# A change to a kernel

A Trainium2 kernel in raw Bass. Each change is traced through the code before it is run; then its result is given, and at the end why.

## The inputs

From the reference program:

~~~python
D_MODEL = 1024
BATCH = 1
SEQ = 2048
DEPTH = 2
N_A_LAYERS = DEPTH // 2
N_B_LAYERS = DEPTH - N_A_LAYERS
ALPHA = (2.0 * DEPTH) ** 0.25
BETA = (8.0 * DEPTH) ** -0.25
LN_EPS = 1e-5
A_HEADS = 4
A_DQK = D_MODEL // 8
A_DV = D_MODEL // 4
A_CHUNK = 64
A_PROJ = 2 * A_HEADS * A_DQK + 2 * A_HEADS * A_DV + 2 * A_HEADS
A_NORM_EPS = 1e-6
B_WINDOWS = (128, 512, 2048)
B_DILATIONS = (1, 4, 16)
B_GROUPS = 3
B_HEADS = 8
B_HEAD_DIM = 64
B_WIDTH = B_HEADS * B_HEAD_DIM
ROPE_THETA = 10000.0
MOE_GROUPS = 4
MOE_EXPERTS_PER_GROUP = 8
MOE_EXPERTS = MOE_GROUPS * MOE_EXPERTS_PER_GROUP
MOE_TOPK = 2
MOE_HIDDEN = D_MODEL // 4
MOE_BLOCK = 128
kernel_name = "yoco_mlstm_dilated_hmoe_deepnorm_adaln"
_drawn_inputs = setup_inputs
def setup_inputs(seed: int = 0) -> dict:
    key = jax.random.key(seed)
    ks = jax.random.split(key, 24)
    f32 = jnp.float32
    d = D_MODEL
    nrm = lambda k, shp: jax.random.normal(k, shp, f32)
    x = nrm(ks[0], (BATCH, SEQ, d))
    c = nrm(ks[1], (BATCH, d))
    offs = jax.random.randint(ks[2], (BATCH, 1), 0, 1024, dtype=jnp.int32)
    positions = (offs + jnp.arange(SEQ, dtype=jnp.int32)[None, :]).astype(jnp.int32)
    ada_w = nrm(ks[3], (DEPTH, d, 6 * d)) * (0.1 * d ** -0.5)
    ada_b = nrm(ks[4], (DEPTH, 6 * d)) * 0.01
    ln_g = 1.0 + 0.02 * nrm(ks[5], (DEPTH, 2, d))
    ln_b = 0.02 * nrm(ks[6], (DEPTH, 2, d))
    a_w_in = nrm(ks[7], (N_A_LAYERS, d, A_PROJ)) * d ** -0.5
    i_bias = 0.1 * nrm(ks[8], (N_A_LAYERS, A_HEADS))
    f_bias = jnp.linspace(3.0, 6.0, A_HEADS, dtype=f32)[None, :] + 0.1 * nrm(ks[9], (N_A_LAYERS, A_HEADS))
    a_b_gate = jnp.concatenate([i_bias, f_bias], axis=-1)
    a_norm_g = 1.0 + 0.02 * nrm(ks[10], (N_A_LAYERS, A_HEADS * A_DV))
    a_w_out = nrm(ks[11], (N_A_LAYERS, A_HEADS * A_DV, d)) * ((A_HEADS * A_DV) ** -0.5 * BETA)
    b_w_kv = nrm(ks[12], (d, 2 * B_GROUPS * B_WIDTH)) * d ** -0.5
    b_w_q = nrm(ks[13], (N_B_LAYERS, d, B_GROUPS * B_WIDTH)) * d ** -0.5
    b_w_o = nrm(ks[14], (N_B_LAYERS, B_WIDTH, d)) * (B_WIDTH ** -0.5 * BETA)
    moe_w_r1 = nrm(ks[15], (DEPTH, d, MOE_GROUPS)) * d ** -0.5
    moe_b_r1 = 0.01 * nrm(ks[16], (DEPTH, MOE_GROUPS))
    moe_w_r2 = nrm(ks[17], (DEPTH, d, MOE_EXPERTS)) * d ** -0.5
    moe_b_r2 = 0.01 * nrm(ks[18], (DEPTH, MOE_EXPERTS))
    moe_w_gate = nrm(ks[19], (DEPTH, MOE_EXPERTS, d, MOE_HIDDEN)) * d ** -0.5
    moe_w_up = nrm(ks[20], (DEPTH, MOE_EXPERTS, d, MOE_HIDDEN)) * d ** -0.5
    moe_w_down = nrm(ks[21], (DEPTH, MOE_EXPERTS, MOE_HIDDEN, d)) * (MOE_HIDDEN ** -0.5 * BETA)
    return {"x": x, "c": c, "positions": positions, "ada_w": ada_w, "ada_b": ada_b,
            "ln_g": ln_g, "ln_b": ln_b, "a_w_in": a_w_in, "a_b_gate": a_b_gate, "a_norm_g": a_norm_g,
            "a_w_out": a_w_out, "b_w_kv": b_w_kv, "b_w_q": b_w_q, "b_w_o": b_w_o,
            "moe_w_r1": moe_w_r1, "moe_b_r1": moe_b_r1, "moe_w_r2": moe_w_r2, "moe_b_r2": moe_b_r2,
            "moe_w_gate": moe_w_gate, "moe_w_up": moe_w_up, "moe_w_down": moe_w_down}
def setup_inputs(seed=0):
    import zlib
    import numpy as np
    out = dict(_drawn_inputs(seed))
    spreads = {}
    factors = {'ada_b': 3.64, 'a_norm_g': 18.5, 'moe_b_r1': 8.0, 'moe_b_r2': 6.613}
    for name, (base, spread) in spreads.items():
        noise = np.random.default_rng([zlib.crc32(name.encode()), seed]).standard_normal(out[name].shape)
        drawn = base * np.exp(spread * noise) if base else spread * noise
        out[name] = __import__('jax').numpy.asarray(drawn.astype(out[name].dtype))
    for name, factor in factors.items():
        out[name] = (out[name] * factor).astype(out[name].dtype)
    return out
~~~

## The kernel

This version passes the check below. Parts that the changes do not touch are left out, as marked.

~~~python
from contextlib import ExitStack
import numpy as np
import concourse.bass as bass
from concourse import mybir
F32 = mybir.dt.float32
F32R = mybir.dt.float32r
I32 = mybir.dt.int32
U32 = mybir.dt.uint32
ALU = mybir.AluOpType
ACT = mybir.ActivationFunctionType
AX_X = mybir.AxisListType.X
ds = bass.ds
P = 128
D = 1024
S = 2048
DEPTH = 2
NT = S // P
KD = D // P
ALPHA = (2.0 * DEPTH) ** 0.25
LN_EPS = 1e-5
AH, DQK, DV = 4, D // 8, D // 4
# ... lines 22 to 24 left out
WINDOWS, DILATIONS = (128, 512, 2048), (1, 4, 16)
assert all(w // dil == P for w, dil in zip(WINDOWS, DILATIONS))
G, BH, DH = 3, 8, 64
# ... lines 28 to 34 stand in the diff
HID = D // 4
NB = (2 * S + NE * (P - 1)) // P
NBP = 64
MACRO = 512
CH = 512
# ... lines 40 to 61 left out
def settle(eng, waited):
    eng.sem_inc(waited, 1)
def wait_from(eng, sem, count):
    if not (isinstance(count, int) and count <= 0):
        eng.wait_ge(sem, count)
def skewed(eng, stages):
    most, least = max(lead for _, lead in stages), min(lead for _, lead in stages)
    first = 2 - least + (least % 2)
# ... lines 70 to 81 left out
class Phase:
    def __init__(self, nc, name):
        self.nc, self.name, self.stack, self.sems = nc, name, ExitStack(), []
    def sb(self, name, shape, dtype=F32):
        return self.stack.enter_context(self.nc.sbuf_tensor(f"{self.name}_{name}", shape, dtype))
    def ps(self, name, shape, dtype=F32):
        return self.stack.enter_context(self.nc.psum_tensor(f"{self.name}_{name}", shape, dtype))
    def sem(self, name):
        s = self.stack.enter_context(self.nc.semaphore(f"{self.name}_{name}"))
        self.sems.append(s.num)
        return s
# ... lines 93 to 104 left out
class RopeTables:
    def __init__(self, nc, d, ph):
        HH = DH // 2
        self.nc, self.d = nc, d
        self.pos, self.posf = ph.sb("pos", [P, NT], I32), ph.sb("posf", [P, NT])
        self.freq = ph.sb("freq", [P, HH])
        self.ang = ph.sb("ang", [P, NT, HH])
        self.turns = ph.sb("turns", [P, 2, NT, HH])
        self.cs = ph.sb("cs", [P, 2, NT, HH])
        self.p_in, self.r_ready, self.cs_ready, self.cs_stored = ph.sem("p_in"), ph.sem("r_ready"), ph.sem("cs_ready"), ph.sem("cs_stored")
    def load(self, sp):
        d = self.d
        sp.dma_start(self.pos[:, :], d["positions"].rearrange("b (c p) -> p (b c)", p=P), allow_slow_non_contiguous=True).then_inc(self.p_in, 16)
        sp.dma_start(self.freq[:, :], d["consts"][:, C_FREQ:C_FREQ + DH // 2]).then_inc(self.p_in, 16)
# ... lines 119 to 149 left out
def modulation(nc, d):
    NCH = 6 * D // CH
    WB, KP = 4, KD // 2
    with Phase(nc, "mod") as ph:
# ... lines 154 to 158 left out
        part = ph.sb("part", [P, 2, CH])
        row = ph.sb("row", [1, 2, CH])
        acc = [ph.ps(f"acc{j}", [P, CH]) for j in range(2)]
        c_in, cond_ready, part_ready = ph.sem("c_in"), ph.sem("cond_ready"), ph.sem("part_ready")
        w_in = [ph.sem(f"w_in{j}") for j in range(WB)]
        acc_ready, row_ready = ph.sem("acc_ready"), ph.sem("row_ready")
        stored, waited = [ph.sem(f"stored{j}") for j in range(2)], ph.sem("waited")
        w_dram = d["ada_w"][0].rearrange("(p k) n -> p k n", k=KD)
        tables = RopeTables(nc, d, ph)
        def chunks(eng, step):
# ... lines 169 to 234 left out
def project_qk(nc, d):
    NM = S // MACRO
    NGT = 2 * AH
    WC = 2 * QK + NGT
    RING = AH
    with Phase(nc, "pqk") as ph:
        wst = ph.sb("wst", [P, KD, WC])
        ws = ph.sb("ws", [P, 2, KD, WC], F32R)
        bias = ph.sb("bias", [NGT, 1])
# ... lines 244 to 247 left out
        mm = [ph.ps(f"mm{i}", [P, MACRO]) for i in range(RING)]
# ... lines 249 to 251 left out
        b_in, st_q, st_k, st_g, waited = (ph.sem(s) for s in ("b_in", "st_q", "st_k", "st_g", "waited"))
        WK = 2
# ... lines 254 to 272 left out
                def store(m, j):
                    tok = ds(m * MACRO, MACRO)
                    sp.wait_ge(q_ev, AH * m + AH)
                    settle(sp, waited)
                    sp.dma_start(d["qkT"][0:AH, :, tok].rearrange("h p t -> p h t"), out[:, 0:AH, :]).then_inc(st_q, 16)
                    sp.wait_ge(k_ev, AH * m + AH)
                    settle(sp, waited)
                    sp.dma_start(d["qkT"][AH:2 * AH, :, tok].rearrange("h p t -> p h t"), out[:, AH:2 * AH, :]).then_inc(st_k, 16)
                    sp.wait_ge(g_ev, m + 1)
                    settle(sp, waited)
                    sp.dma_start(d["gates"].rearrange("g h t -> (g h) t")[:, tok], gates[:, :]).then_inc(st_g, 16)
# ... lines 284 to 313 left out
                def load(m):
                    act.dma_start(full[:, :, :], d["hT"][:, :, ds(m * MACRO, MACRO)].rearrange("k p t -> p k t")).then_inc(h_in, 16)
# ... lines 316 to 368 left out
        t0 = ph.sb("t0", [AH, S])
# ... lines 370 to 378 left out
        ident = ph.sb("ident", [P, P])
# ... lines 380 to 384 left out
        g_in, c_in, out_done = ph.sem("g_in"), ph.sem("c_in"), ph.sem("out_done")
# ... lines 386 to 461 left out
def mlstm(nc, d):
    with Phase(nc, "ml") as ph:
        q = ph.sb("q", [P, 2, AH, P])
        kT = ph.sb("kT", [P, 2, AH, P])
# ... lines 466 to 474 left out
        ident = ph.sb("ident", [P, P])
# ... lines 476 to 494 left out
        c_in, k_ready = ph.sem("c_in"), ph.sem("k_ready")
# ... lines 496 to 498 left out
        stored = [ph.sem(f"stored{j}") for j in range(2)]
        scores_ready, dwin_ready, dw_ready, iw_ready, kw_ready = (ph.sem(x) for x in ("scores_ready", "dwin_ready", "dw_ready", "iw_ready", "kw_ready"))
        sc_ready, num_ready, upd_ready, state_ready = (ph.sem(x) for x in ("sc_ready", "num_ready", "upd_ready", "state_ready"))
        rden_ready, ht_ready, hn_ready, ng_done, y_ready, waited = (ph.sem(x) for x in ("rden_ready", "ht_ready", "hn_ready", "ng_done", "y_ready", "waited"))
        cq_ready, v_ready, std_ready = ph.sem("cq_ready"), ph.sem("v_ready"), ph.sem("std_ready")
        with nc.Block() as block:
# ... lines 505 to 520 left out
                def store(c, j):
                    sp.wait_ge(y_ready, c + 1)
                    settle(sp, waited)
                    sp.dma_start(d["y"][ds(c * P, P), :], y[:, j, :]).then_inc(stored[j], 16)
# ... lines 525 to 538 left out
                def scores(c, j):
                    wait_from(pe, sc_ready, c)
                    wait_from(pe, iw_ready, c)
                    wait_from(pe, kw_ready, c)
                    pe.wait_ge(qk_in[j], 16 * (c - j) + 32)
                    for h in range(AH):
                        ins = nc.tensor.matmul(bR[:, h, :], sel[:, h, :], rowbm[:, ds(c * P, P)], start=True, stop=True)
                    for h in range(AH):
                        nc.tensor.transpose(bK[:, h, :], kT[:, j, h, :], ident[:, :])
                    for h in range(AH):
                        ins = nc.tensor.matmul(bS[:, h, :], kT[:, j, h, :], q[:, j, h, :], start=True, stop=True)
                    ins.then_inc(scores_ready, 1)
# ... lines 551 to 596 left out
            def _(dve):
# ... lines 598 to 619 left out
                def weigh(c, j):
                    dve.wait_ge(dw_ready, c + 1)
                    nc.vector.tensor_tensor(sc[:, j, :, :], bS[:, :, :], dw[:, :, :], ALU.mult).then_inc(sc_ready, 1)
# ... lines 623 to 647 left out
                def gate(c, j):
# ... lines 649 to 665 left out
def after_mixer(nc, d, l):
    K = KD if l == 0 else BW // P
    W = K * P
    name = f"am{l}"
    with Phase(nc, name) as ph:
# ... lines 671 to 674 left out
        ident = ph.sb("ident", [P, P])
        cols = ph.sb("cols", [P, 2, KD])
# ... lines 677 to 687 left out
        nb = ph.sb("nb", [P, 2, 1])
        lg = ph.sb("lg", [P, 2, NR])
        if l:
            o = ph.sb("o", [P, 2, G, HP * OW])
            coef = ph.sb("coef", [P, 2, G, BH])
            cd = ph.sb("cd", [P, G, BH])
# ... lines 694 to 704 left out
        pieces = [(slice(k, k + 2), slice(half * CH, (half + 1) * CH)) for half in range(2) for k in range(0, K, 2)]
# ... lines 706 to 713 left out
        with nc.Block() as block:
# ... lines 715 to 795 left out
            def _(act):
                def weights_hi(some):
                    for n in some:
                        rows, cut = pieces[n]
# ... lines 800 to 818 left out
                def normalise(c, j):
                    act.wait_ge(nb_ready, c + 1)
                    nc.scalar.activation(z[:, j, :], z[:, j, :], ACT.Identity, bias=nb[:, j, 0:1], scale=std[:, j, 2:3]).then_inc(xn_ready, 1)
                def modulate(c, j):
                    act.wait_ge(xtp_ready, c + 1)
                    wait_from(act, lg_acc, c)
                    for k in range(KD):
                        ins = nc.scalar.activation(hT[:, k, :], xtp[k // 4][:, k % 4, :], ACT.Identity,
                                                   bias=cols[:, 0, k:k + 1], scale=cols[:, 1, k:k + 1])
# ... lines 828 to 830 left out
            def _(dve):
                dve.wait_ge(c_in, 16 * 10)
                nc.vector.tensor_scalar(cols[:, 1, :], cols[:, 1, :], 1.0, None, ALU.add).then_inc(cols_ready, 1)
                nc.vector.tensor_scalar(gain[:, :], gain[:, :], 1.0, None, ALU.add)
                def weights_lo(some):
                    for n in some:
                        rows, cut = pieces[n]
                        dve.wait_ge(whi_ready, n + 1)
                        nc.vector.tensor_tensor(ws[:, 1, rows, cut], w[:, rows, cut], ws[:, 0, rows, cut], ALU.subtract).then_inc(wlo_ready, 1)
                def rest_of_weights(c, j):
                    if isinstance(c, int) and c == 0:
                        weights_lo(range(HALF, 2 * HALF))
# ... lines 843 to 849 stand in the diff
                    dve.drain()
                    for g in range(G):
                        ins = nc.vector.tensor_tensor(coef[:, j, g, :], mx[:, :], m[:, g, :], ALU.subtract)
                    ins.then_inc(e_in, 1)
# ... lines 854 to 860 stand in the diff
                    nc.vector.tensor_tensor(dn[:, :], dn[:, :], cd[:, 2, :], ALU.add)
                    dve.drain()
                    nc.vector.reciprocal(dn[:, :], dn[:, :])
                    dve.drain()
                    nc.vector.tensor_tensor(coef[:, j, :, :], coef[:, j, :, :], dn[:, :].rearrange("p (o h) -> p o h", o=1).to_broadcast([P, G, BH]), ALU.mult)
                    dve.drain()
                    wait_from(dve, y_ready, c)
                    for g in range(G):
                        ins = nc.vector.tensor_tensor(og[:, g, :].rearrange("p (h e) -> p h e", e=DH), v[:, g, :, 0:DH],
                                                      coef[:, j, g, :].rearrange("p (h o) -> p h o", o=1).to_broadcast([P, BH, DH]), ALU.mult)
# ... lines 871 to 892 left out
                def scale(c, j):
# ... lines 894 to 921 left out
def route(nc, d, l):
    with Phase(nc, f"rt{l}") as ph:
# ... lines 924 to 926 left out
        before = ph.sb("before", [P, P])
        ones = ph.sb("ones", [P, P])
        tokf = ph.sb("tokf", [P, NT])
        rows = ph.sb("rows", [P, P])
# ... lines 931 to 950 left out
        both = ph.sb("both", [P, NT, NE])
# ... lines 952 to 965 left out
        in_sem, e_in, e_out, d_in, d_out = (ph.sem(s) for s in ("in", "e_in", "e_out", "d_in", "d_out"))
# ... lines 967 to 1101 left out
        ident = ph.sb("ident", [P, P])
        cols = ph.sb("cols", [P, 2, KD])
# ... lines 1104 to 1125 left out
        wd_in, stored = ([ph.sem(f"{n}{j}") for j in range(2)] for n in ("wd_in", "stored"))
# ... lines 1127 to 1243 left out
                def store(b, j):
                    act.wait_ge(acc_ready, b + 2)
                    act.wait_ge(stored[j], 8 * (b - j) + 16)
                    nc.scalar.activation(y[:, j, CH:D], acc[1][:, :], ACT.Copy).then_inc(y_act, 1)
                    act.wait_ge(y_act, b + 2)
                    act.wait_ge(y_dve, b + 2)
                    settle(act, waited)
                    act.dma_start(d["ybuf"][ds(b * P, P), :], y[:, j, :]).then_inc(stored[j], 16)
# ... lines 1252 to 1282 left out
                def output(b, j):
                    dve.wait_ge(acc_ready, b + 2)
                    dve.wait_ge(stored[j], 8 * (b - j) + 16)
                    nc.vector.tensor_copy(y[:, j, 0:CH], acc[0][:, :]).then_inc(y_dve, 1)
# ... lines 1287 to 1315 left out
class LaterModulation:
    CW = 6 * D // NT
    def __init__(self, nc, d, ph):
        self.nc, self.d, CW = nc, d, self.CW
        self.c, self.cond, self.ones = ph.sb("m_c", [P, KD]), ph.sb("m_cond", [P, KD]), ph.sb("m_ones", [P, 1])
        self.w, self.b = ph.sb("m_w", [P, 2, KD, CW]), ph.sb("m_b", [1, 6 * D])
        self.part, self.row = ph.sb("m_part", [P, 2, CW]), ph.sb("m_row", [1, 2, CW])
        self.acc = ph.ps("m_acc", [P, CW])
        self.m_in, self.m_cond_ready, self.part_ready, self.row_ready, self.acc_ready, self.m_waited = (
            ph.sem(s) for s in ("m_in", "m_cond_ready", "m_part_ready", "m_row_ready", "m_acc_ready", "m_waited"))
        self.w_in, self.row_st = ([ph.sem(f"m_{n}{j}") for j in range(2)] for n in ("w_in", "row_st"))
# ... lines 1327 to 1329 left out
    def sync_stages(self, sp):
        CW, w_dram = self.CW, self.d["ada_w"][1].rearrange("(p k) n -> p k n", k=KD)
        def load(c, j):
            wait_from(sp, self.part_ready, c - 1)
            settle(sp, self.m_waited)
            sp.dma_start(self.w[:, j, :, :], w_dram[:, :, ds(c * CW, CW)]).then_inc(self.w_in[j], 16)
        def store(c, j):
            sp.wait_ge(self.row_ready, c + 1)
            settle(sp, self.m_waited)
            sp.dma_start(self.d["mod"][1:2, ds(c * CW, CW)], self.row[:, j, :]).then_inc(self.row_st[j], 16)
# ... lines 1340 to 1372 left out
class Combine:
    def __init__(self, nc, d, l, ph, lead=0, x2_used=None):
# ... lines 1375 to 1386 left out
        self.nb = ph.sb("nb", [P, 2, 1])
        self.cb_in, self.y0_ready, self.z_ready, self.v_ready, self.std_ready, self.nb_ready, self.xn_ready, self.xg_ready, self.x2_ready = (
            ph.sem(s) for s in ("cb_in", "y0_ready", "z_ready", "v_ready", "std_ready", "nb_ready", "xn_ready", "xg_ready", "x2_ready"))
        self.gained, self.y_used, self.waited = ph.sem("gained"), ph.sem("y_used"), ph.sem("cb_waited")
        self.x1_in, self.stored = ([ph.sem(f"{n}{j}") for j in range(2)] for n in ("x1_in", "stored"))
# ... lines 1392 to 1397 left out
    def sync_stages(self, sp):
        def load(c, j):
            wait_from(sp, self.z_ready, c - 1)
            settle(sp, self.waited)
            sp.dma_start(self.x1[:, j, :], self.d["x1"][ds(c * P, P), :]).then_inc(self.x1_in[j], 16)
        def store(c, j):
            sp.wait_ge(self.x2_ready, c + 1)
            settle(sp, self.waited)
            sp.dma_start(self.out[ds(c * P, P), :], self.x2[:, j, :]).then_inc(self.stored[j], 16)
# ... lines 1407 to 1448 left out
    def vector_stages(self, dve):
# ... lines 1450 to 1468 left out
        def scale(c, j):
# ... lines 1470 to 1499 left out
def project(nc, d, which):
    first_layer = which == "vo"
    turned_in = which in ("v", "q")
    fused, roped_out, modulated = which == "k", which in ("k", "q"), which in ("vo", "q")
    HH = DH // 2
    NBK = 2 * AH * DV // CH if first_layer else G
    WC = NBK * CH
    with Phase(nc, f"p{which}") as ph:
        ws = ph.sb("ws", [P, 2, KD, WC], F32R)
        WR, WK = 3, 2
        wst = ph.sb("wst", [P, WR, WK, CH])
        ident = ph.sb("ident", [P, P])
        hT = ph.sb("hT", [P, 2, 2, KD, P], F32R)
        tp = [ph.ps(f"tp{i}", [P, 4, P]) for i in range(2)]
        mm = [ph.ps(f"mm{i}", [P, CH]) for i in range(NBK)]
        (c_in, cols_ready, whi_ready, wlo_ready, tp_ready, full_ready, hi_ready, lo_ready, mm_ready, ev, roped_ready, rt_ready, rT_ready, csb_ready, waited) = (
            ph.sem(s) for s in ("c_in", "cols_ready", "whi_ready", "wlo_ready", "tp_ready", "full_ready", "hi_ready", "lo_ready", "mm_ready", "ev",
                                "roped_ready", "rt_ready", "rT_ready", "csb_ready", "waited"))
        x_in, st = ([ph.sem(f"{n}{j}") for j in range(2)] for n in ("x_in", "st"))
        w_in = [ph.sem(f"w_in{j}") for j in range(WR)]
        if modulated:
            cols = ph.sb("cols", [P, 2, KD])
        if modulated or fused:
            full = ph.sb("full", [P, KD, P])
        if roped_out:
            cs = ph.sb("cs", [P, 2, NT, HH])
            csb = ph.sb("csb", [P, 2, HH])
            part = ph.sb("part", [P, 4, G, BH, HH])
            roped = ph.sb("roped", [P, G, BH, 2, HH])
# ... lines 1529 to 1535 stand in the diff
        x_dram = d["x"][0] if first_layer else d.get("x2")
# ... lines 1537 to 1543 stand in the diff
        pieces = [(slice(k, k + WK), slice(g * CH, (g + 1) * CH)) for g in range(NBK) for k in range(0, KD, WK)]
        def xT(j):
            return x[:, j, :].rearrange("p (k t) -> p k t", k=KD)
        with nc.Block() as block:
            @block.sync
            def _(sp):
# ... lines 1550 to 1553 left out
                sp.dma_start(ident[:, :], d["consts"][:, C_ID:C_ID + P]).then_inc(c_in, 16)
                if roped_out:
                    sp.dma_start(cs[:, :, :, :].rearrange("p a c e -> p (a c e)"), d["cs"]).then_inc(c_in, 16)
                if modulated:
                    load_mod_columns(sp, nc, d, cols, 0 if first_layer else 1, (0, 1), c_in)
                def load(c, j):
                    wait_from(sp, (full_ready if modulated else lo_ready) if turned_in else tp_ready, c - 1)
                    settle(sp, waited)
                    if turned_in:
                        sp.dma_start(xT(j), d["x2T"][:, :, ds(c * P, P)].rearrange("k p t -> p k t")).then_inc(x_in[j], 16)
                    else:
                        sp.dma_start(x[:, j, :], x_dram[ds(c * P, P), :]).then_inc(x_in[j], 16)
                def store(c, j):
                    sp.wait_ge(ev, NBK * c + NBK)
                    settle(sp, waited)
                    sp.dma_start(d[out_dram][ds(c * P, P), :], vo[:, j, :, :].rearrange("p g n -> p (g n)")).then_inc(st[j], 16)
                def store_rows(c, j):
                    sp.wait_ge(full_ready, c + 1)
                    settle(sp, waited)
                    sp.dma_start(d["x2T" if fused else "hT"][:, :, ds(c * P, P)].rearrange("k p t -> p k t"), full[:, :, :]).then_inc(full_st, 16)
                def store_roped(c, j):
                    sp.wait_ge(rT_ready, G * c + G)
# ... lines 1576 to 1640 left out
            def _(act):
                def weights_hi(some):
                    for n in some:
                        rows, cut = pieces[n]
                        act.wait_ge(w_in[n % WR], 16 * (n // WR + 1))
                        nc.scalar.activation(ws[:, 0, rows, cut], wst[:, n % WR, :, :], ACT.Copy).then_inc(whi_ready, 1)
                def transposed(c, j):
# ... lines 1648 to 1651 left out
                    if modulated:
                        wait_from(act, lo_ready, c)
                        if first_layer:
                            wait_from(act, full_st, 16 * c)
# ... lines 1656 to 1658 left out
                    else:
                        wait_from(act, mm_ready, NBK * (c - 1))
# ... lines 1661 to 1664 left out
                def whole_rows(c, j):
                    act.wait_ge(lo_ready, c + 1)
                    wait_from(act, full_st, 16 * c)
                    for i in range(2):
                        ins = nc.scalar.activation(full[:, i * 4:(i + 1) * 4, :], tp[i][:, :, :], ACT.Copy)
                    ins.then_inc(full_ready, 1)
                def turned(c, j):
                    wait_from(act, st[0], 16 * c)
                    for g in range(G):
                        act.wait_ge(rt_ready, G * c + g + 1)
                        nc.scalar.activation(rT[:, g, :, :], rt[g][:, :, :], ACT.Copy).then_inc(rT_ready, 1)
                def values(c, j):
                    wait_from(act, st[j], 8 * (c - j))
# ... lines 1678 to 1688 stand in the diff
                def rest_of_weights(c, j):
                    if isinstance(c, int) and c == 0:
                        weights_hi(range(FIRST, len(pieces)))
                skewed(act, [(transposed, 1)] + ([(whole_rows, 1)] if fused else []) + [(rest_of_weights, 1)] + (cb.scalar_stages(act) if fused else []) + [(turned, -1) if roped_out else (values, 0)])
# ... lines 1693 to 1698 stand in the diff
                    dve.drain().then_inc(cols_ready, 1)
                if fused:
                    cb.vector_start(dve)
                if roped_out:
                    dve.wait_ge(c_in, 16 * NC_IN)
                def weights_lo(some):
                    for n in some:
                        rows, cut = pieces[n]
                        dve.wait_ge(whi_ready, n + 1)
                        v.tensor_tensor(ws[:, 1, rows, cut], wst[:, n % WR, :, :], ws[:, 0, rows, cut], ALU.subtract).then_inc(wlo_ready, 1)
# ... lines 1709 to 1714 left out
                def split(c, j):
                    if modulated:
                        dve.wait_ge(full_ready, c + 1)
                        wait_from(dve, mm_ready, NBK * (c - 1))
                        v.tensor_copy(hT[:, j, 0, :, :], full[:, :, :]).then_inc(hi_ready, 1)
                    else:
                        dve.wait_ge(hi_ready, c + 1)
                        for i in range(2):
                            four = slice(i * 4, (i + 1) * 4)
                            ins = v.tensor_tensor(hT[:, j, 1, four, :], xT(j)[:, four, :] if turned_in else tp[i][:, :, :], hT[:, j, 0, four, :], ALU.subtract)
                        ins.then_inc(lo_ready, 1)
                def rotate(c, j, g):
                    if g == 0:
                        wait_from(dve, roped_ready, c)
                        v.tensor_copy(csb[:, :, :], cs[:, :, ds(c, 1), :]).then_inc(csb_ready, 1)
                        dve.wait_ge(csb_ready, c + 1)
                    sin, cos = (csb[:, a, :].rearrange("p (o e) -> p o e", o=1).to_broadcast([P, BH, HH]) for a in range(2))
                    dve.wait_ge(mm_ready, G * c + g + 1)
# ... lines 1733 to 1736 left out
                    v.tensor_tensor(part[:, 3, g, :, :], m[:, :, 0, :], sin, ALU.mult).then_inc(ev, 1)
# ... lines 1738 to 1743 left out
            def _(pool):
# ... lines 1745 to 1747 left out
                def rope_sums(c, j):
                    pool.wait_ge(ev, G * c + G)
                    wait_from(pool, rt_ready, G * c)
                    r = roped[:, :, :, :, :].rearrange("p g h a e -> p (g h) a e")
                    q = part[:, :, :, :, :].rearrange("p q g h e -> p q (g h) e")
# ... lines 1753 to 1756 left out
                    pool.wait_ge(cb.cb_in, 80)
                stages = (cb.pool_stages(pool) if fused else []) + ([(lo, 1)] if modulated else []) + ([(rope_sums, 0)] if roped_out else [])
                if stages:
# ... lines 1760 to 1943 stand in the diff
    modulation(nc, d)
    project(nc, d, "vo")
    project_qk(nc, d)
# ... lines 1947 to 1958 left out
SCRATCH = {
    "mod": ((DEPTH, 6 * D), F32),
    "hT": ((KD, P, S), F32),
    "x2T": ((KD, P, S), F32),
    "qkT": ((2 * AH, DQK, S), F32), "vo": ((S, 2 * AH * DV), F32), "gates": ((2, AH, S), F32),
    "rowbm": ((AH, S), F32), "colq": ((P, NT * NQT * AH), F32), "decay": ((P, 2 * AH * NT), F32),
# ... lines 1965 to 1971 stand in the diff
def kernel(**inputs):
    import numpy as _np
    import concourse.bacc as _bacc
# ... lines 1975 to 1982 left out
    d["out"] = nc.dram_tensor("out_0_dram", (1, S, D), F32, kind="ExternalOutput").ap()
    for name, (shape, dtype) in SCRATCH.items():
# ... lines 1985 to 1988 left out
~~~

## The check

Each version is built for the chip and then run in the instruction-level simulator with its race detector on. The run must end, and the outputs must be finite and agree with the reference within bounds. A version can fail by a data race, a semaphore race, a deadlock, NaN or inf, wrong values, a read of memory that it has not written, or a refusal by the build. The simulator fills memory that was never written with NaN and refuses most reads of bytes that still belong to an earlier tile.

## Change 1, to the kernel above

~~~diff
--- before.py
+++ after.py
@@ -28,7 +28,8 @@
 BW = BH * DH
 QW = G * BW
 HP = BH // 2
-OW = 2 * (DH + 2)
+VW = DH + 2
+OW = 2 * VW
 MG, ME = 4, 8
 NE = MG * ME
 NR = MG + NE
@@ -843,7 +844,7 @@
                 weights_lo(range(HALF))
                 def branch_maxima(c, j):
                     dve.wait_ge(y_in[j], 8 * (c - j) + 16)
-                    m = o[:, j, :, :].rearrange("p g (h e) -> p g h e", e=DH + 2)[:, :, :, DH]
+                    m = o[:, j, :, :].rearrange("p g (h e) -> p g h e", e=DH + 2)[:, :, :, DH + 1]
                     nc.vector.tensor_tensor(mx[:, :], m[:, 0, :], m[:, 1, :], ALU.min)
                     dve.drain()
                     nc.vector.tensor_tensor(mx[:, :], mx[:, :], m[:, 2, :], ALU.min)
@@ -854,7 +855,7 @@
                 def branches(c, j):
                     v = o[:, j, :, :].rearrange("p g (h e) -> p g h e", e=DH + 2)
                     dve.wait_ge(e_ready, c + 1)
-                    nc.vector.tensor_tensor(cd[:, :, :], coef[:, j, :, :], v[:, :, :, DH + 1], ALU.mult)
+                    nc.vector.tensor_tensor(cd[:, :, :], coef[:, j, :, :], v[:, :, :, DH], ALU.mult)
                     dve.drain()
                     nc.vector.tensor_tensor(dn[:, :], cd[:, 0, :], cd[:, 1, :], ALU.add)
                     dve.drain()
@@ -1529,7 +1530,8 @@
             rT = ph.sb("rT", [P, G, 4, P])
             rt = [ph.ps(f"rt{i}", [P, 4, P]) for i in range(G)]
         else:
-            vo = ph.sb("vo", [P, 2, NBK, CH])
+            VC = CH if first_layer else BH * VW
+            vo = ph.sb("vo", [P, 2, NBK, VC])
         cb = Combine(nc, d, 0, ph, lead=3, x2_used=tp_ready) if fused else None
         lm = LaterModulation(nc, d, ph) if which == "v" else None
         x = cb.x2 if fused else ph.sb("x", [P, 2, D])
@@ -1537,7 +1539,7 @@
         w_dram, col0 = {"vo": (d.get("a_w_in"), 2 * QK), "k": (d.get("b_w_kv"), 0), "v": (d.get("b_w_kv"), QW), "q": (d.get("b_w_q"), 0)}[which]
         w_dram = w_dram if which in ("k", "v") else w_dram[0]
         out_dram = {"vo": "vo", "k": "kT", "v": "v", "q": "qT"}[which]
-        full_st = ph.sem("full_st")
+        full_st, ones_ready = ph.sem("full_st"), ph.sem("ones_ready")
         w_rows = w_dram.rearrange("(p k) n -> p k n", k=KD)
         NC_IN = 1 + roped_out + 2 * modulated
         FIRST = KD // WK
@@ -1678,11 +1680,17 @@
                     for g in range(NBK):
                         act.wait_ge(mm_ready, NBK * c + g + 1)
                         gate = first_layer and g >= NBK // 2
-                        nc.scalar.activation(vo[:, j, g, :], mm[g][:, :], ACT.Sigmoid if gate else ACT.Copy).then_inc(ev, 1)
+                        if first_layer:
+                            nc.scalar.activation(vo[:, j, g, :], mm[g][:, :], ACT.Sigmoid if gate else ACT.Copy).then_inc(ev, 1)
+                        else:
+                            heads = vo[:, j, g, :].rearrange("p (h e) -> p h e", h=BH)[:, :, 0:DH]
+                            nc.scalar.activation(heads, mm[g][:, :].rearrange("p (h e) -> p h e", h=BH), ACT.Copy).then_inc(ev, 1)
                 if modulated:
                     act.wait_ge(cols_ready, 1)
                 if fused:
                     act.wait_ge(cb.cb_in, 80)
+                if which == "v":
+                    act.wait_ge(ones_ready, 1)
                 if lm:
                     lm.scalar_start(act)
                 weights_hi(range(FIRST))
@@ -1693,6 +1701,8 @@
             @block.vector
             def _(dve):
                 v = nc.vector
+                if which == "v":
+                    v.memset(vo[:, :, :, :], 1.0).then_inc(ones_ready, 1)
                 if modulated:
                     dve.wait_ge(c_in, 16 * NC_IN)
                     v.tensor_scalar(cols[:, 1, :], cols[:, 1, :], 1.0, None, ALU.add)
@@ -1760,184 +1770,189 @@
                     skewed(pool, stages)
 def attention(nc, d):
     NBLK = S // P
-    UN = 2 * NBLK
-    BODY = 2 * UN
-    RS, RT, RB, GRP = 4, 2, 4, 8
+    PER = NBLK // 2
+    NH = G * HP
+    NG = NH * PER
+    class Group:
+        def __init__(self, n):
+            self.n, self.hpi, self.jj = n, n // PER, n % PER
+            self.g, self.hp, self.par = self.hpi // HP, self.hpi % HP, self.hpi % 2
+            self.dil = DILATIONS[self.g]
+            nb = NBLK // self.dil
+            self.blocks = (2 * self.jj, 2 * self.jj + 1)
+            self.prev = [j % nb > 0 for j in self.blocks]
+            self.t0 = [(j % nb) * P * self.dil + j // nb for j in self.blocks]
+            self.units = [(jb, hh) for jb in range(2) for hh in range(2)]
+            self.slots, s = {}, 0
+            for jb, hh in self.units:
+                for half in range(2 if self.prev[jb] else 1):
+                    self.slots[jb, hh, half] = s
+                    s += 1
+            self.chunks = s
+    groups = [Group(n) for n in range(NG)]
+    def acts(n):
+        return n
+    def dves(n):
+        return sum(groups[m].chunks > 4 for m in range(n))
+    PIECES = [1 if dil == 1 or dil * P == S else dil for dil in DILATIONS]
+    def by_block(a, g):
+        dil = DILATIONS[g]
+        if dil == 1:
+            return [a.rearrange("(j i) c -> i j c", i=P)]
+        if dil * P == S:
+            return [a.rearrange("(i r) c -> i r c", i=P)]
+        pieces = a.rearrange("(n i r) c -> r i n c", i=P, r=dil)
+        return [pieces[r] for r in range(dil)]
+    def split(a, g):
+        n = NBLK // PIECES[g]
+        return [a[:, r * n:(r + 1) * n] for r in range(PIECES[g])]
+    def loads(hpi):
+        return sum(2 + PIECES[h // HP] for h in range(hpi % 2, hpi + 1, 2))
+    def stores(hpi):
+        return sum(PIECES[h // HP] for h in range(hpi % 2, hpi + 1, 2))
     with Phase(nc, "at") as ph:
         ident = ph.sb("ident", [P, P])
         band = ph.sb("band", [P, 2 * P])
         q = ph.sb("q", [P, 2, S])
         k = ph.sb("k", [P, 2, S])
-        v = ph.sb("v", [P, 2, NBLK, P])
-        o = ph.sb("o", [P, 2, NBLK, 2, DH + 2])
-        pr = ph.sb("pr", [P, RB, 2 * P])
-        pT = ph.sb("pT", [P, RB, 2 * P])
-        bs = [ph.ps(f"bs{i}", [P, 2 * P]) for i in range(RS)]
-        bt = [ph.ps(f"bt{i}", [P, 2 * P]) for i in range(RT)]
-        bo = [ph.ps(f"bo{i}", [P, GRP // 2, 2, DH]) for i in range(2)]
-        (c_in, s_ready, m_ready, p_ready, t_ready, pT_act, pT_dve, pv_ready, o_ready, waited) = (
-            ph.sem(s) for s in ("c_in", "s_ready", "m_ready", "p_ready", "t_ready", "pT_act", "pT_dve", "pv_ready", "o_ready", "waited"))
-        in_sem, stored, used = ([ph.sem(f"{n}{j}") for j in range(2)] for n in ("in", "stored", "used"))
-        def unit(g, u):
-            par, j, hh = u // UN, (u % UN) // 2, u % 2
-            dil = DILATIONS[g]
-            nb = NBLK // dil
-            return par, j, hh, j % nb > 0, (j % nb) * P * dil + j // nb, dil
-        PIECES = [1 if dil == 1 or dil * P == S else dil for dil in DILATIONS]
-        def by_block(a, g):
-            dil = DILATIONS[g]
-            if dil == 1:
-                return [a.rearrange("(j i) c -> i j c", i=P)]
-            if dil * P == S:
-                return [a.rearrange("(i r) c -> i r c", i=P)]
-            pieces = a.rearrange("(n i r) c -> r i n c", i=P, r=dil)
-            return [pieces[r] for r in range(dil)]
-        def split(a, g):
-            n = NBLK // PIECES[g]
-            return [a[:, r * n:(r + 1) * n] for r in range(PIECES[g])]
-        def loads(g, i):
-            return sum((2 + PIECES[h]) * (HP // 2) for h in range(g)) + (2 + PIECES[g]) * (i + 1)
-        def stores(g, i):
-            return sum(PIECES[h] * (HP // 2) for h in range(g)) + PIECES[g] * i
-        def on_act(u):
-            return u % 2 == 0
-        def evacuated(eng, b, u):
-            eng.wait_ge(pT_act if on_act(u) else pT_dve, (BODY // 2) * b + u // 2 + 1)
-        def copy_out(u, g, copy):
-            n = 2 * P if unit(g, u)[3] else P
-            return copy(pT[:, u % RB, 0:n], bt[u % RT][:, 0:n])
-        def bodies(eng, body):
-            for g in range(G):
-                with eng.Fori(0, HP // 2) as i:
-                    body(g, i, g * (HP // 2) + i)
+        v = ph.sb("v", [P, 2, NBLK, OW])
+        o = ph.sb("o", [P, 2, NBLK, 2, VW])
+        pr = ph.sb("pr", [P, 2, 4, 2 * P])
+        pT = ph.sb("pT", [P, 2, 8, P])
+        bs = [[ph.ps(f"bs{i}{h}", [P, 2, 2 * P]) for h in range(2)] for i in range(2)]
+        bt = [ph.ps(f"bt{i}", [P, 4, P]) for i in range(2)]
+        bo = [ph.ps(f"bo{i}", [P, 2, 2, VW]) for i in range(2)]
+        (c_in, s_ready, m_ready, p_ready, t_ready, pT_act, pT_dve, pv_ready, o_ready) = (
+            ph.sem(s) for s in ("c_in", "s_ready", "m_ready", "p_ready", "t_ready", "pT_act", "pT_dve", "pv_ready", "o_ready"))
+        in_sem, stored = ([ph.sem(f"{n}{j}") for j in range(2)] for n in ("in", "stored"))
         with nc.Block() as block:
             @block.sync
             def _(sp):
-                for par in range(2):
-                    sp.sem_inc(stored[par], 16)
                 sp.dma_start(ident[:, :], d["consts"][:, C_ID:C_ID + P]).then_inc(c_in, 16)
                 sp.dma_start(band[:, :], d["consts"][:, C_BAND:C_BAND + 2 * P]).then_inc(c_in, 16)
-                def body(g, i, b):
-                    for par in range(2):
-                        hp = i * 2 + par
-                        sp.wait_ge(used[par], b + 1)
-                        settle(sp, waited)
-                        sp.dma_start(q[:, par, :], d["qT"][ds(g * HP + hp, 1), :, :].rearrange("o p t -> p (o t)")).then_inc(in_sem[par], 16)
-                        sp.dma_start(k[:, par, :], d["kT"][ds(g * HP + hp, 1), :, :].rearrange("o p t -> p (o t)")).then_inc(in_sem[par], 16)
-                        for dst, src in zip(split(v[:, par, :, :], g), by_block(d["v"][:, ds(g * BW + hp * P, P)], g)):
-                            sp.dma_start(dst, src).then_inc(in_sem[par], 16)
-                bodies(sp, body)
+                def load(hpi):
+                    g, hp, par = hpi // HP, hpi % HP, hpi % 2
+                    if hpi >= 2:
+                        sp.wait_ge(pv_ready, PER * (hpi - 1))
+                    sp.dma_start(q[:, par, :], d["qT"][g * HP + hp]).then_inc(in_sem[par], 16)
+                    sp.dma_start(k[:, par, :], d["kT"][g * HP + hp]).then_inc(in_sem[par], 16)
+                    col = (g * HP + hp) * OW
+                    for dst, src in zip(split(v[:, par, :, :], g), by_block(d["v"][:, col:col + OW], g)):
+                        sp.dma_start(dst, src).then_inc(in_sem[par], 16)
+                def store(hpi):
+                    g, hp, par = hpi // HP, hpi % HP, hpi % 2
+                    sp.wait_ge(o_ready, PER * (hpi + 1))
+                    src = o[:, par, :, :, :].rearrange("p j h e -> p j (h e)")
+                    for s_, t_ in zip(split(src, g), by_block(d["o"][g][:, hp * OW:(hp + 1) * OW], g)):
+                        sp.dma_start(t_, s_).then_inc(stored[par], 16)
+                load(0)
+                load(1)
+                for hpi in range(NH):
+                    if hpi + 2 < NH:
+                        load(hpi + 2)
+                    store(hpi)
+                for par in range(2):
+                    sp.wait_ge(stored[par], 16 * stores(NH - 2 + par))
             @block.tensor
             def _(pe):
                 pe.wait_ge(c_in, 32)
-                pe.sem_inc(used[0], 1)
-                pe.sem_inc(used[1], 1)
-                def body(g, i, b):
-                    def scores(u):
-                        par, j, hh, prev, t0, dil = unit(g, u)
-                        if u % UN == 0:
-                            pe.wait_ge(in_sem[par], 16 * loads(g, i))
-                        if u >= RS:
-                            pe.wait_ge(m_ready, BODY * b + u - RS + 1)
+                def scores(x):
+                    if x.jj == 0:
+                        pe.wait_ge(in_sem[x.par], 16 * loads(x.hpi))
+                    if x.n >= 2:
+                        pe.wait_ge(m_ready, 4 * (x.n - 1))
+                    for jb, hh in x.units:
+                        t0, dil = x.t0[jb], x.dil
                         rows = slice(hh * DH, (hh + 1) * DH)
-                        first = t0 - P * dil if prev else t0
-                        n = 2 * P if prev else P
-                        nc.tensor.matmul(bs[u % RS][:, 0:n], q[rows, par, t0:t0 + (P - 1) * dil + 1:dil], k[rows, par, first:first + (n - 1) * dil + 1:dil],
-                                         start=True, stop=True).then_inc(s_ready, 1)
-                    def turn(u):
-                        prev = unit(g, u)[3]
-                        pe.wait_ge(p_ready, BODY * b + u + 1)
-                        if u >= RT:
-                            evacuated(pe, b, u - RT)
-                        for h in range(2 if prev else 1):
-                            ins = nc.tensor.transpose(bt[u % RT][:, h * P:(h + 1) * P], pr[:, u % RB, h * P:(h + 1) * P], ident[:, :])
-                        ins.then_inc(t_ready, 1)
-                    def weigh(u):
-                        par, j, hh, prev, t0, dil = unit(g, u)
-                        evacuated(pe, b, u)
-                        if u % GRP == 0:
-                            pe.wait_ge(o_ready, (BODY // GRP) * b + u // GRP + 1)
-                        out = bo[(u // GRP) % 2][:, (u % GRP) // 2, hh, :]
-                        cols = slice(hh * DH, (hh + 1) * DH)
-                        if prev:
-                            nc.tensor.matmul(out, pT[:, u % RB, 0:P], v[:, par, j - 1, cols], start=True, stop=False)
-                        ins = nc.tensor.matmul(out, pT[:, u % RB, P:2 * P] if prev else pT[:, u % RB, 0:P], v[:, par, j, cols], start=not prev, stop=True)
-                        ins.then_inc(pv_ready, 1)
-                        if u % UN == UN - 1:
-                            pe.wait_ge(pv_ready, BODY * b + u + 1)
-                            pe.sem_inc(used[par], 1)
-                    scores(0)
-                    scores(1)
-                    for u in range(BODY):
-                        if u + 2 < BODY:
-                            scores(u + 2)
-                        turn(u)
-                        if u:
-                            weigh(u - 1)
-                    weigh(BODY - 1)
-                bodies(pe, body)
+                        first, n = (t0 - P * dil, 2 * P) if x.prev[jb] else (t0, P)
+                        nc.tensor.matmul(bs[x.n % 2][hh][:, jb, 0:n], q[rows, x.par, t0:t0 + (P - 1) * dil + 1:dil],
+                                         k[rows, x.par, first:first + (n - 1) * dil + 1:dil], start=True, stop=True).then_inc(s_ready, 1)
+                def turn(x):
+                    if x.n:
+                        pe.wait_ge(pT_act, acts(x.n))
+                        if dves(x.n):
+                            pe.wait_ge(pT_dve, dves(x.n))
+                    for jb, hh in x.units:
+                        pe.wait_ge(p_ready, 4 * x.n + 2 * jb + hh + 1)
+                        for half in range(2 if x.prev[jb] else 1):
+                            s = x.slots[jb, hh, half]
+                            ins = nc.tensor.transpose(bt[s // 4][:, s % 4, :], pr[:, x.n % 2, 2 * jb + hh, half * P:(half + 1) * P], ident[:, :])
+                    ins.then_inc(t_ready, 1)
+                def weigh(x):
+                    pe.wait_ge(pT_act, acts(x.n + 1))
+                    if dves(x.n + 1):
+                        pe.wait_ge(pT_dve, dves(x.n + 1))
+                    if x.n >= 2:
+                        pe.wait_ge(o_ready, x.n - 1)
+                    for jb, hh in x.units:
+                        halves = 2 if x.prev[jb] else 1
+                        for half in range(halves):
+                            j = x.blocks[jb] - (halves - 1 - half)
+                            ins = nc.tensor.matmul(bo[x.n % 2][:, jb, hh, 0:DH + 1], pT[:, x.n % 2, x.slots[jb, hh, half], :],
+                                                   v[:, x.par, j, hh * VW:hh * VW + DH + 1], start=half == 0, stop=half == halves - 1)
+                    ins.then_inc(pv_ready, 1)
+                scores(groups[0])
+                scores(groups[1])
+                turn(groups[0])
+                for n in range(NG):
+                    if n + 2 < NG:
+                        scores(groups[n + 2])
+                    if n + 1 < NG:
+                        turn(groups[n + 1])
+                    weigh(groups[n])
             @block.scalar
             def _(act):
-                act.sem_inc(o_ready, 2)
-                def body(g, i, b):
-                    def exp(u):
-                        par, j, hh, prev, t0, dil = unit(g, u)
-                        n = 2 * P if prev else P
-                        act.wait_ge(m_ready, BODY * b + u + 1)
-                        nc.scalar.activation(pr[:, u % RB, 0:n], pr[:, u % RB, 0:n], ACT.Exp, scale=-1.0, bias=o[:, par, j, hh, DH:DH + 1],
-                                             accum_out=o[:, par, j, hh, DH + 1:DH + 2]).then_inc(p_ready, 1)
-                    def output(u):
-                        par, j = u // UN, (u % UN) // 2
-                        act.wait_ge(pv_ready, BODY * b + u + 1)
-                        nc.scalar.activation(o[:, par, j + 1 - GRP // 2:j + 1, :, 0:DH], bo[(u // GRP) % 2][:, :, :, :], ACT.Copy).then_inc(o_ready, 1)
-                        if u % UN == UN - 1:
-                            act.wait_ge(o_ready, (BODY // GRP) * b + u // GRP + 3)
-                            act.wait_ge(p_ready, BODY * b + u + 1)
-                            settle(act, waited)
-                            src = o[:, par, :, :, :].rearrange("p j h e -> p j (h e)")
-                            for s_, t_ in zip(split(src, g), by_block(d["o"][g][:, ds((i * 2 + par) * OW, OW)], g)):
-                                act.dma_start(t_, s_).then_inc(stored[par], 16)
-                    exp(0)
-                    for u in range(BODY):
-                        if u + 1 < BODY:
-                            exp(u + 1)
-                        if on_act(u):
-                            act.wait_ge(t_ready, BODY * b + u + 1)
-                            if u >= RB:
-                                act.wait_ge(pv_ready, BODY * b + u - RB + 1)
-                            copy_out(u, g, lambda dst, src: nc.scalar.activation(dst, src, ACT.Copy)).then_inc(pT_act, 1)
-                        if u % GRP == 1 and u > 1:
-                            output(u - 2)
-                    output(BODY - 1)
-                bodies(act, body)
-                for par in range(2):
-                    act.wait_ge(stored[par], 16 * sum(PIECES[g] * (HP // 2) for g in range(G)) + 16)
+                def exps(x):
+                    for jb, hh in x.units:
+                        n = 2 * P if x.prev[jb] else P
+                        act.wait_ge(m_ready, 4 * x.n + 2 * jb + hh + 1)
+                        part = pr[:, x.n % 2, 2 * jb + hh, 0:n]
+                        nc.scalar.activation(part, part, ACT.Exp, scale=-1.0, bias=o[:, x.par, x.blocks[jb], hh, DH + 1:DH + 2]).then_inc(p_ready, 1)
+                def copy_out(x):
+                    act.wait_ge(t_ready, x.n + 1)
+                    if x.n >= 2:
+                        act.wait_ge(pv_ready, x.n - 1)
+                    nc.scalar.activation(pT[:, x.n % 2, 0:4, :], bt[0][:, :, :], ACT.Copy).then_inc(pT_act, 1)
+                def output(x):
+                    act.wait_ge(pv_ready, x.n + 1)
+                    nc.scalar.activation(o[:, x.par, 2 * x.jj:2 * x.jj + 2, :, 0:DH + 1], bo[x.n % 2][:, :, :, 0:DH + 1], ACT.Copy).then_inc(o_ready, 1)
+                exps(groups[0])
+                exps(groups[1])
+                copy_out(groups[0])
+                for n in range(NG):
+                    if n + 2 < NG:
+                        exps(groups[n + 2])
+                    if n + 1 < NG:
+                        copy_out(groups[n + 1])
+                    output(groups[n])
             @block.vector
             def _(dve):
                 dve.wait_ge(c_in, 32)
-                def body(g, i, b):
-                    def mask(u):
-                        par, j, hh, prev, t0, dil = unit(g, u)
-                        n = 2 * P if prev else P
-                        if u % UN == 0:
-                            dve.wait_ge(stored[par], 16 * stores(g, i) + 16)
-                        dve.wait_ge(s_ready, BODY * b + u + 1)
-                        if u >= RB:
-                            dve.wait_ge(t_ready, BODY * b + u - RB + 1)
-                        settle(dve, waited)
-                        nc.vector.tensor_tensor_reduce(out=pr[:, u % RB, 0:n], in0=bs[u % RS][:, 0:n], in1=band[:, 2 * P - n:2 * P], scale=-DH ** -0.5,
-                                                       scalar=3e38, op0=ALU.add, op1=ALU.min, accum_out=o[:, par, j, hh, DH:DH + 1]).then_inc(m_ready, 1)
-                    mask(0)
-                    mask(1)
-                    for u in range(BODY):
-                        if u + 2 < BODY:
-                            mask(u + 2)
-                        if not on_act(u):
-                            dve.wait_ge(t_ready, BODY * b + u + 1)
-                            if u >= RB:
-                                dve.wait_ge(pv_ready, BODY * b + u - RB + 1)
-                            copy_out(u, g, nc.vector.tensor_copy).then_inc(pT_dve, 1)
-                bodies(dve, body)
+                def masks(x):
+                    if x.jj == 0 and x.hpi >= 2:
+                        dve.wait_ge(stored[x.par], 16 * stores(x.hpi - 2))
+                    if x.n >= 2:
+                        dve.wait_ge(t_ready, x.n - 1)
+                    for jb, hh in x.units:
+                        n = 2 * P if x.prev[jb] else P
+                        dve.wait_ge(s_ready, 4 * x.n + 2 * jb + hh + 1)
+                        nc.vector.tensor_tensor_reduce(out=pr[:, x.n % 2, 2 * jb + hh, 0:n], in0=bs[x.n % 2][hh][:, jb, 0:n], in1=band[:, 2 * P - n:2 * P],
+                                                       scale=-DH ** -0.5, scalar=3e38, op0=ALU.add, op1=ALU.min,
+                                                       accum_out=o[:, x.par, x.blocks[jb], hh, DH + 1:DH + 2]).then_inc(m_ready, 1)
+                def copy_out(x):
+                    if x.chunks > 4:
+                        dve.wait_ge(t_ready, x.n + 1)
+                        if x.n >= 2:
+                            dve.wait_ge(pv_ready, x.n - 1)
+                        nc.vector.tensor_copy(pT[:, x.n % 2, 4:x.chunks, :], bt[1][:, 0:x.chunks - 4, :]).then_inc(pT_dve, 1)
+                masks(groups[0])
+                masks(groups[1])
+                copy_out(groups[0])
+                for n in range(NG):
+                    if n + 2 < NG:
+                        masks(groups[n + 2])
+                    if n + 1 < NG:
+                        copy_out(groups[n + 1])
 def trunk(nc, d):
     pool_dma = {n: [nc.semaphore(f"{n}_pool_dma{j}").__enter__() for j in range(2)] for n in ("ex0", "ex1", "cb0", "cb1")}
     d["pool_dma"] = pool_dma.__getitem__
@@ -1965,7 +1980,7 @@
     "y": ((S, D), F32), "x1": ((S, D), F32), "x2": ((S, D), F32), "lg": ((S, NR), F32),
     "slots": ((P, NBP), I32), "dest": ((P, 2 * NT), I32), "wt": ((P, 2 * NT), F32), "block_e": ((1, NBP), I32),
     "ybuf": ((NB * P, D), F32),
-    "kT": ((G * HP, P, S), F32), "qT": ((G * HP, P, S), F32), "cs": ((P, NT * DH), F32), "v": ((S, QW), F32), "o": ((G, S, HP * OW), F32),
+    "kT": ((G * HP, P, S), F32), "qT": ((G * HP, P, S), F32), "cs": ((P, NT * DH), F32), "v": ((S, G * BH * VW), F32), "o": ((G, S, HP * OW), F32),
 }
 _INS = ["x", "c", "positions", "ada_w", "ada_b", "ln_g", "ln_b", "a_w_in", "a_b_gate", "a_norm_g", "a_w_out", "b_w_kv", "b_w_q", "b_w_o",
         "moe_w_r1", "moe_b_r1", "moe_w_r2", "moe_b_r2", "moe_w_gate", "moe_w_up", "moe_w_down"]
~~~

### Trace

1. The diff, hunk by hunk.
- `VW = DH + 2` = 66, so `OW` stays 132.
- `branch_maxima` reads column `DH + 1` (65) of `o`. `branches` reads column `DH` (64) as the denominator.
- `vo` in `project` becomes [P, 2, 3, 528] for "v". "vo" keeps `CH`.
- New semaphore `ones_ready`.
- `values` writes columns 0:64 of each 66-wide head. ACT gains a wait on `ones_ready`.
- DVE gains a memset of `vo` to 1.0.
- `attention` is unrolled into 96 groups of four units. New tiles are `v`, `pr`, `pT`, and in PSUM `bs[2][2]`, `bt[2]`, `bo[2]`. The stores move to SP, and `used`, `waited`, `settle` and the `Fori` bodies go.
- Scratch `v` becomes (S, 1584).

2. Column roles. The DVE mask puts the minimum in `accum_out=o[..., DH + 1:DH + 2]`, and exp takes its bias from the same column. Column 64 comes from `bo[..., 0:DH + 1]`, the product with column 64 of `v`, which the memset holds at 1.0. Sum and minimum therefore sit where `branches` and `branch_maxima` read them. Masked entries contribute through their exp exactly as the old `accum_out` sum did.

3. Is the ones column written before use? `v.memset(vo[:, :, :, :], 1.0).then_inc(ones_ready, 1)` is the first DVE instruction, and ACT waits for 1 before any `values`. `values` writes 0:DH only. The store waits for `ev`, which follows ACT's wait, so both writes precede the DMA. Row width 3 × 528 = 1584 equals the scratch width. Growth is 384 bytes.

4. Space in "v", since the tile set is large: `ws` 98304, `wst` 12288, `ident` 512, `hT` 16384, `vo` 12672, `x` 8192, `m_w` 24576, `m_b` 24576, `m_part` and `m_row` 6144, small tiles about 70. The sum is about 203,700 against about 212,992, so it closes.

5. Load indices. `col = (g * HP + hp) * OW` ends at 11 × 132 + 132 = 1584. For dilation 4, `PIECES` is 4. Piece r holds blocks 4r to 4r+3, and `t0 = (j % 4) * 512 + j // 4` agrees. For dilation 16, block j is residue j, also in agreement. `loads(0)` = 3, so PE waits for 48. `loads(10)` covers hpi 0, 2, 4, 6, 8, 10: 3+3+6+6+3+3 = 24, a wait for 384.

6. Reuse of `q`, `k`, `v`. `load(2)` waits `pv_ready` ≥ 8, which means all eight groups of hpi 0 are weighed, and their scores came before. PE has then passed its `in_sem[0]` wait, so the new increments cannot meet the old wait. `load(11)` waits for 80, the end of hpi 9. Closed.

7. Reuse of `o`. Masks of hpi 2 wait `stored[0]` ≥ 16 × `stores(0)` = 16. ACT's `output` follows through `m_ready`, `p_ready`, `t_ready` and `pv_ready`. The final waits use `stores(10)` and `stores(11)` = 1+1+4+4+1+1 = 12, so 192 each. Closed.

8. Rings, at group 2: `scores` waits `m_ready` 4; `masks` waits `t_ready` 1; ACT's `copy_out` waits `pv_ready` 1; `turn` waits `pT_act` 2 and `pT_dve` `dves(2)`; `weigh` waits `o_ready` 1. Each names the end of group 0, or of group 1 for the single `bt` pair. At n = 95 the same forms give `m_ready` 376 and `o_ready` 94, the ends of group 93. Group 0 has `prev` False, True, so 6 chunks: ACT copies 0:4 and DVE 4:6. In dilation 16 `prev` is never true, so chunks = 4, all written before ACT reads `bt[0]`.

9. Can the queues stall one another? PE: scores 0, 1, turn 0, scores 2, turn 1, weigh 0. DVE: masks 0, 1, copy 0, masks 2 (needs turn 0). ACT: exps 0, 1, copy 0, exps 2 (needs masks 2), copy 1, output 0. Turn 2 needs copy 1, which precedes it with nothing owed to turn 2. At the parity change, scores of group 16 come at n = 14 and need `load(2)`, which needs weigh 7. No cycle appears. The direct waits use constants, and what the removed `settle` served is not visible.

10. PSUM sizes. `bs[i][h]` is 2 × 256 × 4 = 2048 bytes, one bank each, four banks. `bt` takes two more. `bo` is 1056 bytes each; whether raw allocation pads to a bank is not shown. With padding the total is eight banks.

11. Row tiles. hh = 0 reads rows 0:64 and hh = 1 rows 64:128. They write separate banks `bs[i][0]` and `bs[i][1]`, so no two row tiles share a bank if the full-bank tensors start on bank boundaries. In `bo` and `bs` each `start=True` group is complete before the next starts in that bank. The cleared bits cost nothing.

12. Does DVE read a `bs` bank while PE still writes it? PE's order in group 0 is (0,0) into `bs[0][0][:, 0, :]`, (0,1) into `bs[0][1][:, 0, :]`, (1,0) into `bs[0][0][:, 1, :]`, (1,1) into `bs[0][1][:, 1, :]`, each with `.then_inc(s_ready, 1)`. DVE's first mask waits `s_ready, 4 * x.n + 2 * jb + hh + 1` = 1 and reads `in0=bs[x.n % 2][hh][:, jb, 0:n]`, the first half of `bs[0][0]`. PE's (1,0) write into the second half of the same 2 KiB bank has no wait between it and that read. Its only wait, `m_ready, 4 * (x.n - 1)`, covers group n − 2 and is taken before unit (0,0). The mask does not wait for `s_ready` 3.

13. The bytes are disjoint, so an address check alone finds nothing. The Trainium skill's PSUM page says that two engines on one bank and quadrant at once raise a collision, disjoint columns included, and that PSUM must be guarded by bank. All 128 partitions are involved, so no quadrant separates them. The same pair stands in every one of the 96 groups and in `bs[i][1]` with `s_ready` 2 against unit (1,1). The old units each had their own `bs` tensor.

14. The other PSUM tiles are handed over whole. `t_ready` comes once after the last transpose, `pv_ready` once after the last product, and ACT and DVE read different `bt` tensors.

15. Weighing: values, indices, reuse and queue order close. The one open finding is step 12, a PE write and a DVE read in one bank with nothing ordering them, met in the first group of attention. It counts as a fault if the detector works by bank; by bytes alone the version would pass, with the `v` reload of step 6 as the riskiest access, closed by `sp.wait_ge(pv_ready, PER * (hpi - 1))`. The forecast is a PSUM bank conflict, with real doubt about the detector's granularity.

Verdict before the run: it fails with a data race (chance of passing: 42 in 100).

### Result

The version failed with a data race.

~~~text
PsumBankConflict: PSUM bank conflict (core 0): DVE READ(at_bs00) and the earlier PE WRITE(at_bs00) both use PSUM bank 0, partitions 0-31, and nothing orders them: the earlier instruction is PE instruction #10251 and engine DVE is only synchronized with PE instructions through #10249.
Prior Instruction I-11165 :  PE Matmult out=[dt.float32@at_bs00_set+256:[[512, 128], [1, 256]]] in=[dt.float32@at_k_set:[[4096, 64], [1, 256]], dt.float32@at_q_set+128:[[4096, 64], [1, 128]]] start_tensor_calc=True stop_tensor_calc=True tile_size=(64, 128) tile_position=(0, 0)  update:S[at_s_ready]++1
Current Instruction I-14964 : DVE TENSOR_TENSOR_REDUCE_ADD_MIN wait:S[at_s_ready]>=1 out=[dt.float32@at_pr_set:[[2048, 128], [1, 128]], dt.float32@at_o_set+65:[[4224, 128], [1, 1]]] in=[dt.float32@at_bs00_set:[[512, 128], [1, 128]], dt.float32@at_band_set+128:[[256, 128], [1, 128]], 300000000000000000000000000000000000000, -0.125] isa_opcode=174 verify=True op_name=TENSOR_TENSOR_REDUCE_ADD_MIN rd1_en=True subdim=0 shape=CustomDveShape.TTSS imm2=0.0 row=1 perf_max=0 stateful=False 
~~~

## Trying a fix

Step 12 found it: PE #10251 writes `at_bs00_set+256`, unit (1,0); DVE's mask waits `at_s_ready` >= 1 and is synchronized only through #10249, unit (0,0). The mask must wait for its bank's second write: 3 for hh = 0, 4 for hh = 1.

~~~diff
--- before.py
+++ after.py
@@ -1936,5 +1936,5 @@
                     for jb, hh in x.units:
                         n = 2 * P if x.prev[jb] else P
-                        dve.wait_ge(s_ready, 4 * x.n + 2 * jb + hh + 1)
+                        dve.wait_ge(s_ready, 4 * x.n + hh + 3)
                         nc.vector.tensor_tensor_reduce(out=pr[:, x.n % 2, 2 * jb + hh, 0:n], in0=bs[x.n % 2][hh][:, jb, 0:n], in1=band[:, 2 * P - n:2 * P],
                                                        scale=-DH ** -0.5, scalar=3e38, op0=ALU.add, op1=ALU.min,
~~~

Counts 4n + 3 and 4n + 4 follow the last write into `bs[..][0]` and `bs[..][1]`, and `m_ready` already holds group n + 2 back until all four masks are done. `scores` has no wait between its units, so the later count adds no deadlock. `bt` and `bo` are handed over whole. The remaining risk is a fault hidden behind this one, in values or in the removed `settle` calls; the recounted reuse waits make it moderate. Chance of passing: 84 in 100.

The patched version passed the check.

The run confirms that waiting for the bank's second write clears the conflict and that the check finds no second fault behind it; the patched version was not run on a chip. The patch cures the fault. It gives up the overlap of each `jb` = 0 mask with the matmuls up to the second write of its bank; the `hh` = 0 mask can still run beside unit (1,1), which writes the other bank. The cause's "must wait" is too strong: PE could instead have waited on `m_ready` before each `jb` = 1 write.

## Why change 1 failed

The rule is on the Trainium skill's PSUM page: guard PSUM by bank × quadrant, because disjoint columns collide too. Before the change each unit in flight had its own `bs` tensor, `bs[u % RS]`, and within a body PE waited on `m_ready` before reusing one (`u >= RS`).

A run on a chip can be harmed: by that page, an overlap raises `PSUM_COLLISION` and colliding readers mostly get wrong data.

The trace in hindsight. The forecast was right, and step 12 decided it with the same pair that the message prints.

Step 12 is false in "Its only wait, `m_ready`": `scores` also has `pe.wait_ge(in_sem[x.par], 16 * loads(x.hpi))` when `x.jj == 0`, and in group 0 the `m_ready` wait is skipped by `if x.n >= 2`. Neither orders the pair, so the finding stands.

Step 13 is false in "each had their own `bs` tensor": the old units took four in turn, `bs[u % RS]` with `RS` = 4, guarded by the `m_ready` wait once `u >= RS`.

The message settles step 15's doubt about granularity: for two engines in PSUM, the detector reports by bank and partitions, not bytes. That bears on step 10 as well. The old `bs` tensors took 1024 bytes each, and `scores(1)` could write `bs[1]` while `mask(0)` read `bs[0]`. The kernel passed, which speaks for raw allocation padding each PSUM tensor to a bank, `bo` included.

To carry over. When a change packs two matmul outputs into one PSUM bank, check that every write of that bank is ordered against the consumer's reads on the same quadrants, and not only the write of the half it reads. Either the consumer's semaphore count covers the later write, or the later write waits for the consumer. Disjoint columns do not separate two engines.
